# A change to a kernel

A Trainium2 kernel in raw Bass. Each change is traced through the code before it is run; then its result is given, and at the end why.

## The inputs

From the reference program:

~~~python
D_MODEL = 1024
BATCH = 1
SEQ = 128
DEPTH = 2
DEC_BATCH = 1
DEC_SEQ = 512
PAST_LEN = 256
GRID_W = 64
N_EVEN = (DEPTH + 1) // 2
N_ODD = DEPTH // 2
N_MOD = 9
D_FF = 2816
EPS = 1e-6
ROPE_BASE = 10000.0
NEG = -1e30
MLA_HEADS = 8
MLA_NOPE = 64
MLA_ROPE = 32
MLA_QK = MLA_NOPE + MLA_ROPE
MLA_V = 64
MLA_Q_LORA = 256
MLA_KV_LORA = 128
M_HEADS = 4
M_DK = 64
M_DV = 128
M_CHUNK = 128
S_HEADS = 16
S_KV_HEADS = 4
S_GROUP = S_HEADS // S_KV_HEADS
S_HEAD_DIM = 64
S_WINDOW = 128
S_BLOCK = 128
DENSE_Q_BLOCK = 128
DENSE_SWEEP_KEYS = 2048
EVEN_SPLITS = (MLA_Q_LORA, MLA_KV_LORA, MLA_ROPE, M_HEADS * M_DK, M_HEADS * M_DK, M_HEADS * M_DV, M_HEADS * M_DV, 4 * M_HEADS)
EVEN_SPLIT_IDX = tuple(int(v) for v in np.cumsum(EVEN_SPLITS)[:-1])
EVEN_IN = sum(EVEN_SPLITS)
EVEN_MIX = MLA_HEADS * MLA_V + M_HEADS * M_DV
ODD_IN = (S_HEADS + 2 * S_KV_HEADS) * S_HEAD_DIM
ODD_MIX = S_HEADS * S_HEAD_DIM
kernel_name = 'hybrid_mla_mlstm_swa_flow_step'
~~~

The reference program's inputs, by name, type and shape:

~~~text
x_prompt: float32 [1, 128, 1024]
x_sample: float32 [1, 512, 1024]
cache_mla_ckv: float32 [1, 1, 256, 128]
cache_mla_krope: float32 [1, 1, 256, 32]
state_mlstm_C: float32 [1, 1, 2, 4, 64, 128]
state_mlstm_n: float32 [1, 1, 2, 4, 64]
state_mlstm_m: float32 [1, 1, 2, 4]
cache_swa_k: float32 [1, 1, 4, 256, 64]
cache_swa_v: float32 [1, 1, 4, 256, 64]
c: float32 [1, 1024]
c_ctx: float32 [1024]
ada_w: float32 [2, 1024, 9216]
ada_b: float32 [2, 9216]
norm_g: float32 [2, 6, 1024]
ffn_w_gate: float32 [2, 2, 1024, 2816]
ffn_w_up: float32 [2, 2, 1024, 2816]
ffn_w_down: float32 [2, 2, 2816, 1024]
even_w_in: float32 [1, 1024, 1968]
mla_g_qa: float32 [1, 256]
mla_g_kva: float32 [1, 128]
mla_w_qb: float32 [1, 256, 768]
mla_w_kvb: float32 [1, 128, 1024]
mlstm_gate_b: float32 [1, 16]
mlstm_g_out: float32 [1, 512]
even_w_out: float32 [1, 1024, 1024]
odd_w_in: float32 [1, 1024, 1536]
swa_sink: float32 [1, 16]
odd_w_out: float32 [1, 1024, 1024]
~~~

## The kernel

This version passes the check below. Parts that the changes do not touch are left out, as marked.

~~~python
from contextlib import ExitStack
import concourse.bass as bass
from concourse import mybir
F32 = mybir.dt.float32
F32R = mybir.dt.float32r
BF16 = mybir.dt.bfloat16
ACT = mybir.ActivationFunctionType
ALU = mybir.AluOpType
AX = mybir.AxisListType
P = 128
D = 1024
KT = D // P
CTX, LAT = 128, 512
T = CTX + LAT
TH = T // 2
PAST = 256
FF = 2816
FT = FF // P
NMOD = 9
# ... lines 20 to 22 left out
MLA_QK = NOPE + ROPE
M_HEADS, M_DK, M_DV = 4, 64, 128
CHUNKS = T // P
S_HEADS, KV_HEADS, HEAD = 16, 4, 64
KEYS = CTX + PAST + LAT
# ... lines 28 to 35 stand in the diff
    for lay in range(2):
        out = []
        for h in range((MLA_HEADS, KV_HEADS)[lay]):
            for ns in (((-1, 0),), ((-1, 0), (1,), (2,), (3,)))[lay]:
                step = []
# ... lines 41 to 52 left out
def build(nc, io, upto=6):
    with ExitStack() as ctx:
        def sb(name, shape, dt=F32):
            return ctx.enter_context(nc.sbuf_tensor(name, shape, dt))
        def sem(name):
            return ctx.enter_context(nc.semaphore(name))
        xT = sb("xT", [P, KT, T])
# ... lines 60 to 62 left out
        ones = sb("ones", [P, P])
        eps_col = sb("eps_col", [P, 1])
        mods = sb("mods", [P, 2 * NMOD * KT, 2])
# ... lines 66 to 68 left out
        neg_sink = sb("neg_sink", [P, 2 * S_HEADS])
        gains = sb("gains", [P, 8])
        row_bias = sb("row_bias", [P, 3])
        m_in = sb("m_in", [P, 8])
        one_col = sb("one_col", [P, 1])
        ident = sb("ident", [P, P])
        causal = sb("causal", [P, 2, P])
        ones_r = sb("ones_r", [P, P], F32R)
        ident_b = sb("ident_b", [P, P], BF16)
        causal_b = sb("causal_b", [P, 2, 4, P], BF16)
        sink_half = sb("sink_half", [P, 3, 64])
# ... lines 80 to 98 stand in the diff
            hx_lo = fsb("hx_lo", [P, KT, T], F32R)
            tmp = fsb("tmp", [P, 2, T])
            silu_g = tmp
# ... lines 102 to 107 stand in the diff
            ssq = scope.enter_context(nc.sbuf_tensor("ssq", [P, T], F32))
        with ExitStack() as scope:
            def esb(name, shape, dt=F32, s=scope):
                return s.enter_context(nc.sbuf_tensor(name, shape, dt))
            for name in ("below_hx_hi", "below_hx_lo"):
# ... lines 113 to 160 left out
        with ExitStack() as scope:
            for name, shape in (("past_y", [P, KT, T]), ("past_sq", [P, 2, T]), ("past_ssq", [P, T])):
                scope.enter_context(nc.sbuf_tensor(name, shape, F32))
# ... lines 164 to 168 left out
        with ExitStack() as scope:
            scope.enter_context(nc.sbuf_tensor("hx_hi_mla", [P, KT // 2, T], F32))
# ... lines 171 to 174 left out
            scope.enter_context(nc.sbuf_tensor("hx_rest", [P, KT, T], F32))
            with ExitStack() as part:
                diag_e = part.enter_context(nc.sbuf_tensor("diag_e", [P, 4, 4, P], F32R))
            with ExitStack() as part:
                g_inter = part.enter_context(nc.sbuf_tensor("g_inter", [P, 2, LAT], F32))
                floor_m = part.enter_context(nc.sbuf_tensor("floor_m", [P, 2, LAT], F32))
        in_loaded, x_loaded, out_stored = sem("in_loaded"), sem("x_loaded"), sem("out_stored")
        mix_loaded, mix_loaded2, mix_loaded3 = sem("mix_loaded"), sem("mix_loaded2"), sem("mix_loaded3")
        const_ready, attn_const = sem("const_ready"), sem("attn_const")
# ... lines 184 to 193 stand in the diff
        xsq_ready, xsq_used, rstd_ready = sem("xsq_ready"), sem("xsq_used"), sem("rstd_ready")
        pre_ready, hxhi_ready, hx_ready = sem("pre_ready"), sem("hxhi_ready"), sem("hx_ready")
        proj_done = sem("proj_done")
        lora_sq, lora_sum, lora_rstd, lora_ready = sem("lora_sq"), sem("lora_sum"), sem("lora_rstd"), sem("lora_ready")
        built, built_act, built_dve = sem("built"), sem("built_act"), sem("built_dve")
        odd_swap, odd_rope = sem("odd_swap"), sem("odd_rope")
        rounded, s_ready, max_done = sem("rounded"), sem("s_ready"), sem("max_done")
        diag_ready, sink_arg, sink_exp, sink_ready = sem("diag_ready"), sem("sink_arg"), sem("sink_exp"), sem("sink_ready")
        st_ready, p_ready, pv_done = sem("st_ready"), sem("p_ready"), sem("pv_done")
        o_ready, o_scaled, ohi_done, o_done = sem("o_ready"), sem("o_scaled"), sem("ohi_done"), sem("o_done")
        gate_rows, gate_act, rows_ready = sem("gate_rows"), sem("gate_act"), sem("rows_ready")
        turn_ready, turn_act, ml_filled = sem("turn_ready"), sem("turn_act"), sem("ml_filled")
        m_ready, kq_ready, decay_arg, decay_ready = sem("m_ready"), sem("kq_ready"), sem("decay_arg"), sem("decay_ready")
        weigh_ready, gain_ready, state_ready = sem("weigh_ready"), sem("gain_ready"), sem("state_ready")
        numden_ready, head_done = sem("numden_ready"), sem("head_done")
# ... lines 209 to 215 stand in the diff
            chained[chain.name] = chained.get(chain.name, 0) + 1
# ... lines 217 to 222 stand in the diff
            return tile.rearrange("p (n t) -> p n t", n=2)
        def split_hi(act, c, slot, tiles, wait_used=True):
            act.wait_ge(raw_ready[slot], (c // 2) * 16 + 16 if isinstance(c, int) else c * 8 + (16 - 8 * slot))
            if wait_used:
                act.wait_ge(w_used, c - 1)
            nc.scalar.copy(w_hi[:, slot, 0:tiles * P], w_raw[:, slot, 0:tiles * P]).then_inc(hi_done, 1)
        def split_lo(dve, c, slot, tiles, wait_used=True):
            dve.wait_ge(hi_done, c + 1)
            if wait_used:
                dve.wait_ge(w_used, c - 1)
            nc.vector.tensor_tensor(w_lo[:, slot, 0:tiles * P], w_raw[:, slot, 0:tiles * P],
                                    w_hi[:, slot, 0:tiles * P], ALU.subtract).then_inc(lo_done, 1)
        def mod_col(layer, idx, k, cond_i):
            j = (layer * NMOD + idx) * KT + k
            return mods[:, j, cond_i:cond_i + 1]
        SUBS = []
        for layer in range(2):
            SUBS += [dict(kind="ffn", f=2 * layer, layer=layer, idx=0), dict(kind="mix", layer=layer, idx=3),
                     dict(kind="ffn", f=2 * layer + 1, layer=layer, idx=6)]
# ... lines 242 to 248 stand in the diff
            gu0 += FT if s["kind"] == "ffn" else 0
        block = ctx.enter_context(nc.Block())
        BUILD = [("kr", 0), ("gi", 0), ("gf", 0)]
        for h in range(MLA_HEADS):
# ... lines 253 to 278 left out
        def pe_attention(pe, layer):
# ... lines 280 to 346 left out
            def block_values(g, j):
# ... lines 348 to 359 left out
                out, last = ps[:, 6 + g["g"] % 2, 0:width], j == g["keys"] - 1
                cols = slice(64 * (h % 2), 64 * (h % 2) + P)
# ... lines 362 to 372 left out
            blocks = []
# ... lines 374 to 394 left out
        def act_attention(act, layer):
# ... lines 396 to 398 left out
            def round_output(g):
                act.wait_ge(o_scaled, g["g"] + 1)
                dst, src = mixed(hx_hi, g, outs)
# ... lines 402 to 443 left out
        def dve_attention(dve, layer):
# ... lines 445 to 447 left out
            def diagonal(out, column, slot, size=4):
                shape = (P, size, P)
# ... lines 450 to 474 left out
            def low_output(g):
                dve.wait_ge(ohi_done, g["g"] + 1)
                dst, src = mixed(hx_lo, g, outs)
                nc.vector.tensor_tensor(dst, src, mixed(hx_hi, g, outs)[0].bitcast(F32),
                                        ALU.subtract).then_inc(o_done, 1)
            def scaled_output(g):
                r, width, par = g["r"], g["size"] * P, g["g"] % 2
# ... lines 482 to 509 left out
        def pe_mixer(pe, s):
            if s["layer"] == 1:
# ... lines 512 to 526 left out
                last = SWA_GROUPS[-1]
# ... lines 528 to 591 left out
            def first(u):
# ... lines 593 to 615 left out
            for u, (head, d) in enumerate(ML_UNITS):
# ... lines 617 to 630 left out
                for b, (h, _, c) in enumerate(ml_blocks(ML_UNITS[u])):
                    cols = slice(b * P, (b + 1) * P)
                    for which in range(2):
                        part = slice(which * P, (which + 1) * P)
# ... lines 635 to 650 left out
        def act_mixer(act, s):
# ... lines 652 to 720 left out
            for h in range(M_HEADS):
                act.wait_ge(hm_f, h + 1)
                nc.scalar.copy(hx_hi[:, 4 + h, :], hm[:, h, :]).then_inc(hm_hi, 1)
        def dve_mixer(dve, s):
            if s["layer"] == 1:
                dve.wait_ge(proj_done, 16 + 12)
                dve.wait_ge(mix_loaded, 16 * (9 + 5))
                for t in range(10):
                    dve.wait_ge(odd_swap, t + 1)
                    nc.vector.tensor_tensor(turned[:, t % 2, :], ps[:, 4 + t % 4, :], rope_o[:, 1, :], ALU.mult)
                    link(dve, dve_chain, nc.vector.tensor_tensor(po[:, t, CTX:T], po[:, t, CTX:T], rope_o[:, 0, :], ALU.mult))
                    nc.vector.tensor_tensor(po[:, t, CTX:T], po[:, t, CTX:T], turned[:, t % 2, :],
                                            ALU.add).then_inc(odd_rope, 1)
                nc.vector.memset(v_new[:, :, :, 1, :], 1.0)
# ... lines 735 to 740 stand in the diff
                nc.vector.scalar_tensor_tensor(out=pa[:, j, :], in0=pa[:, j, :], scalar=gains[:, j:j + 1],
                                               in1=y[:, 3, :], op0=ALU.mult, op1=ALU.mult).then_inc(lora_ready, 1)
            nc.vector.scalar_tensor_tensor(out=ckv_keys[:, 0:CTX], in0=pa[:, 2, 0:CTX], scalar=gains[:, 2:3],
                                           in1=y[:, 4, 0:CTX], op0=ALU.mult, op1=ALU.mult)
            nc.vector.scalar_tensor_tensor(out=ckv_keys[:, CTX + PAST:KEYS], in0=pa[:, 2, CTX:T], scalar=gains[:, 2:3],
                                           in1=y[:, 4, CTX:T], op0=ALU.mult, op1=ALU.mult).then_inc(lora_ready, 1)
# ... lines 747 to 781 left out
            def seen(row, d, c):
                if d == 0:
                    return rows[0:M_HEADS, row, c * P:(c + 1) * P], rows[0:M_HEADS, row, (c + 1) * P - 1:(c + 1) * P]
                part = rows[32:32 + M_HEADS, row, c * P:(c + 1) * P]
# ... lines 786 to 817 left out
            def weights(u):
                (head, d), rs, blocks = ML_UNITS[u], ml_rows(ML_UNITS[u]), ml_blocks(ML_UNITS[u])
                dve.wait_ge(m_ready, u + 1)
                for b, (h, d_b, c) in enumerate(blocks):
                    cols, row = slice(b * P, (b + 1) * P), 32 * d_b + h
# ... lines 823 to 833 left out
                for b, (h, d_b, c) in enumerate(blocks):
                    last = (b + 1) * P - 1 if d_b == 0 else b * P
# ... lines 836 to 838 left out
            def states(u):
# ... lines 840 to 848 left out
                for j in range(3):
                    c, nxt = order[j], order[j + 1]
                    last = c * P - 1 if d == 0 else (c - 1) * P
# ... lines 852 to 894 left out
            for h in range(M_HEADS):
                dve.wait_ge(hm_hi, h + 1)
                nc.vector.tensor_tensor(hx_lo[:, 4 + h, :], hm[:, h, :], hx_hi[:, 4 + h, :].bitcast(F32),
                                        ALU.subtract).then_inc(mix_ready, 1)
        def sp_mixer_loads(sp, s):
            sp.wait_ge(w_used, s["chunk"])
            if s["layer"] == 0:
                sp.dma_start(w_qb[:], io["w_qb"]).then_inc(mix_loaded, 16)
                for h in range(MLA_HEADS):
                    sp.dma_start(kh[NOPE:MLA_QK, h, CTX:CTX + PAST], io["krope_old"]).then_inc(mix_loaded, 16)
            else:
                for e in range(2):
                    sp.dma_start(v_old[:, :, :, 2 * e, :], io["v_old"][:, e]).then_inc(mix_loaded, 16)
                for dst, name in ((k_old, "k_old"), (rope_o, "rope_o"), (swap_o, "swap_o")):
                    sp.dma_start(dst[:], io[name]).then_inc(mix_loaded, 16)
        def sp_mixer_loads2(sp, s):
            sp.wait_ge(w_used, s["chunk"] + 2 * s["tiles_in"])
            if s["layer"] == 0:
                for dst, name in ((rope_e, "rope_e"), (swap_e, "swap_e"), (pick_rows, "pick_rows"), (w_kvb, "w_kvb")):
                    sp.dma_start(dst[:], io[name]).then_inc(mix_loaded2, 16)
                sp.dma_start(ckv_keys[:, CTX:CTX + PAST], io["ckv_old"]).then_inc(mix_loaded2, 16)
                sp.wait_ge(lora_ready, 3)
                sp.dma_start(io["out_ckv"], ckv_keys[:, 0:CTX]).then_inc(out_stored, 16)
                sp.dma_start(io["out_krope"], pm[NOPE:MLA_QK, PM_GATES, 0:CTX]).then_inc(out_stored, 16)
                sp.wait_ge(o_done, len(MLA_GROUPS))
                sp.dma_start(onehot[0:ROWS], io["onehot"]).then_inc(mix_loaded3, 16)
                sp.dma_start(state0[:], io["state0"]).then_inc(mix_loaded3, 16)
                sp.wait_ge(head_done, len(ML_UNITS))
                sp.dma_start(io["out_state"], state_out[:]).then_inc(out_stored, 16)
                sp.dma_start(io["out_m"], m_in[0:ROWS, 6:7]).then_inc(out_stored, 16)
            else:
                sp.wait_ge(proj_done, 16 + 12)
# ... lines 927 to 958 stand in the diff
                            load(2 * b + (chunk + q), q, ffn_dn[f, b, q], 11)
                    chunk += 2 * KT
                else:
                    name = ("even", "odd")[s["layer"]]
                    for q in range(2):
                        load(chunk + q, q, io[name + "_in"][q], 8)
# ... lines 965 to 972 left out
                    with sp.Fori(1, KT // 2) as b:
                        for q in range(2):
                            load(2 * b + (chunk + q), q, io[name + "_out"][2 * b + q], 8)
                    chunk += KT
            for k in range(KT):
                sp.wait_ge(x_ready[k % 2], KT // 2 * (len(SUBS) - 1) + k // 2 + 1)
                sp.dma_start(io["y"][:, k, :], xT[:, k, :]).then_inc(out_stored, 16)
# ... lines 980 to 1018 stand in the diff
                def rms(count, sums, value):
                    act.wait_ge(sums, value)
                    link(act, act_chain, nc.scalar.activation(halves(rstd[:]), bank_pair(0), ACT.Ln,
                                                              bias=eps_col[:, 0:1], scale=1.0 / D))
                    nc.scalar.activation(rstd[:], rstd[:], ACT.Exp, scale=-0.5).then_inc(rstd_ready, 1)
                gate0 = (s["layer"] * NMOD + s["idx"] + 2) * KT
# ... lines 1025 to 1029 left out
                def squares(n):
                    for k in range(KT):
                        if n == 0:
                            act.wait_ge(x_loaded, 16 * KT)
                        else:
                            act.wait_ge(x_ready[k % 2], KT // 2 * (n - 1) + k // 2 + 1)
                        if KT * n + k >= 2:
                            act.wait_ge(xsq_used, KT * n + k - 1)
# ... lines 1038 to 1043 stand in the diff
                        last = nc.scalar.activation(hx_hi[:, k, a:b], tmp[:, k % 2, a:b], ACT.Identity,
                                                    bias=mod_col(s["layer"], s["idx"], k, ci))
                    last.then_inc(hxhi_ready, 1)
                if s["kind"] == "ffn":
                    g0 = s["gu0"]
                    def gu_block(m, par, next_tiles, chunk=chunk, g0=g0):
                        for q in (2, 3):
                            split_hi(act, 2 * m + (chunk + q), q % 2, next_tiles)
                        act.wait_ge(w_used, 2 * m + (chunk + 2))
                        nc.scalar.activation(halves(silu_g[:, par, :]), bank_pair(2 * par),
                                             ACT.Silu).then_inc(silu_done, 1)
                        act.wait_ge(mul_done, m + (g0 + 1))
                        nc.scalar.copy(halves(hh_hi[:, m, :]), bank_pair(2 * par + 1)).then_inc(hhi_done, 1)
                    with act.Fori(0, FT // 2 - 1) as i:
                        for par in range(2):
                            gu_block(2 * i + par, par, 8)
# ... lines 1060 to 1065 stand in the diff
                                split_hi(act, 2 * b + (chunk + q), q % 2, next_tiles)
                        act.wait_ge(w_used, 2 * b + (chunk + 2))
                        evacuate_gated(y, b, 2 * par, gate0)
                        act.wait_ge(ssq_done, b + ((KT + 1) * n + 1))
                        nc.scalar.activation(halves(sq[:, par, :]), bank_pair(2 * par),
# ... lines 1071 to 1105 left out
                            act.wait_ge(ssq_done, t + ((KT + 1) * n + 1))
                            nc.scalar.activation(halves(sq_m[:, t % 2, :]), bank_pair(2 * (b % 2) + q),
                                                 ACT.Square).then_inc(sq_ready, 1)
                    chunk += KT
# ... lines 1110 to 1116 stand in the diff
            chained[dve_chain.name] = 1
# ... lines 1118 to 1166 stand in the diff
                dve.wait_ge(rstd_ready, 2 * n + 1)
                def scaled(k):
                    if k >= 2:
                        dve.wait_ge(hx_ready, KT * n + k - 1)
                    for ci, (a, b) in enumerate(GROUPS):
                        last = nc.vector.scalar_tensor_tensor(out=tmp[:, k % 2, a:b], in0=xT[:, k, a:b],
                                                              scalar=mod_col(s["layer"], s["idx"] + 1, k, ci),
                                                              in1=rstd[:, a:b], op0=ALU.mult, op1=ALU.mult)
                    last.then_inc(pre_ready, 1)
                def low(k):
                    dve.wait_ge(hxhi_ready, KT * n + k + 1)
                    for ci, (a, b) in enumerate(GROUPS):
                        last = nc.vector.scalar_tensor_tensor(out=hx_lo[:, k, a:b], in0=tmp[:, k % 2, a:b],
# ... lines 1180 to 1182 left out
                    last.then_inc(hx_ready, 1)
                scaled(0)
                for k in range(1, KT):
                    scaled(k)
                    low(k - 1)
# ... lines 1188 to 1196 stand in the diff
                        dve.wait_ge(hhi_done, m + (g0 + 1))
# ... lines 1198 to 1208 stand in the diff
                        if next_tiles:
                            for q in (2, 3):
                                split_lo(dve, 2 * b + (chunk + q), q % 2, next_tiles)
                        dve.wait_ge(sq_ready, b + (KT * n + 1))
                        dve.wait_ge(ssq_done, b + ((KT + 1) * n + 1))
                        nc.vector.tensor_tensor(ssq[:], ssq[:], sq[:, par, :], ALU.add).then_inc(ssq_done, 1)
# ... lines 1215 to 1220 left out
                else:
# ... lines 1222 to 1227 left out
                    for b in range(KT // 2):
# ... lines 1229 to 1234 left out
                        for q in range(2):
# ... lines 1236 to 1238 left out
                            nc.vector.tensor_tensor(ssq_m[:], ssq_m[:], sq_m[:, t % 2, :], ALU.add).then_inc(ssq_done, 1)
# ... lines 1240 to 1242 left out
                def scaled_y(k):
                    nc.vector.tensor_tensor(yb[:, k, :], yb[:, k, :], rstd[:], ALU.mult).then_inc(y_scaled, 1)
                def added(k):
                    dve.wait_ge(y_scaled, KT * n + k + 1)
                    nc.vector.tensor_tensor(xT[:, k, :], xT[:, k, :], yb[:, k, :], ALU.add).then_inc(x_ready[0], 1)
# ... lines 1248 to 1252 left out
        def _(pool):
            for n, s in enumerate(SUBS):
# ... lines 1255 to 1258 left out
                    nc.gpsimd.memset(vaug[:, :, :, P:], 1.0).then_inc(ml_filled, 1)
                yb = y if s["kind"] == "ffn" else y_m
                for k in range(1, KT, 2):
                    pool.wait_ge(y_scaled, KT * n + k + 1)
                    nc.gpsimd.tensor_tensor(xT[:, k, :], xT[:, k, :], yb[:, k, :], ALU.add).then_inc(x_ready[1], 1)
# ... lines 1264 to 1299 stand in the diff
                for w, a in ((wh, hi), (wh, lo), (wl, hi)):
                    for h in range(2):
                        last = nc.tensor.matmul(ps[:, out_bank + h, 0:TH], w, a[:, k, h * TH:(h + 1) * TH],
                                                start=(start and w is wh and a is hi), stop=(stop and w is wl))
                return last
            def product(out_bank, q, hi, lo, k0, tiles, first, last_chunk):
                for t in range(tiles):
                    last = tile_product(out_bank, q, hi, lo, t, k0 + t, first and t == 0, last_chunk and t == tiles - 1)
                last.then_inc(w_used, 1)
            def first_products(chunk, ready):
                pe.wait_ge(lo_done, chunk + 2)
                for t in range(KT):
                    pe.wait_ge(*ready(t))
                    for q in range(2):
                        last = tile_product(2 * q, q, hx_hi, hx_lo, t, t, t == 0, t == KT - 1)
                        if t == KT - 1:
                            last.then_inc(w_used, 1)
            chunk = 0
            for si, s in enumerate(SUBS):
                n = si
                for k in range(KT):
                    pe.wait_ge(xsq_ready, KT * n + k + 1)
                    for h in range(2):
                        last = nc.tensor.matmul(ps[:, h, 0:TH], ones[:], tmp[:, k % 2, h * TH:(h + 1) * TH],
                                                start=(k == 0), stop=(k == KT - 1))
                    last.then_inc(xsq_used, 1)
                pe.wait_ge(rstd_ready, 2 * n + 1)
                if s["kind"] == "ffn":
                    g0 = s["gu0"]
                    def gu_block(m, par, wait_free=True, chunk=chunk, g0=g0, n=n):
                        for q in range(2):
                            pe.wait_ge(lo_done, 2 * m + (chunk + q + 1))
                            if q == 0 and wait_free:
                                pe.wait_ge(block_free, m + (g0 - 1))
                            product(4 * par + 2 * q, q, hx_hi, hx_lo, 0, 8, True, True)
# ... lines 1335 to 1364 left out
                    pe.wait_ge(proj_done, 16 * s["layer"] + 2 * s["tiles_in"])
# ... lines 1366 to 1381 left out
                for h in range(2):
                    last = nc.tensor.matmul(ps[:, h, 0:TH], ones[:], sums[:, h * TH:(h + 1) * TH],
                                            start=True, stop=True)
                last.then_inc(msq_ready, 1)
def lay_out(inp):
    import numpy as np
    f = {k: np.asarray(v) for k, v in inp.items()}
# ... lines 1389 to 1404 stand in the diff
    w = f["ffn_w_down"].reshape(4, 2, 11, P, KT, P).transpose(0, 4, 1, 3, 2, 5)
    out["ffn_dn"] = c(w).reshape(4, KT, 2, P, SLOT)
    def tiles(w):
        n = w.shape[1] // P
        return c(w.reshape(KT, P, n, P).transpose(2, 1, 0, 3)).reshape(n, P, KT * P)
# ... lines 1410 to 1496 left out
def kernel(**inputs):
# ... lines 1498 to 1501 left out
    io = {k[3:]: nc.dram_tensor(k, v.shape, mybir.dt.from_np(v.dtype), kind="ExternalInput").ap()
          for k, v in arrays.items()}
    for name, shape in OUTS.items():
        io[name] = nc.dram_tensor("res_" + name, shape, F32, kind="ExternalOutput").ap()
# ... lines 1506 to 1508 left out
~~~

## The check

Each version is built for the chip and then run in the instruction-level simulator with its race detector on. The run must end, and the outputs must be finite and agree with the reference within bounds. A version can fail by a data race, a semaphore race, a deadlock, NaN or inf, wrong values, a read of memory that it has not written, or a refusal by the build. The simulator fills memory that was never written with NaN and refuses most reads of bytes that still belong to an earlier tile.

## Change 1, to the kernel above

~~~diff
--- before.py
+++ after.py
@@ -28,8 +28,9 @@
 NEG = -1e30
 ROWS = 36
 PM_GATES, PM_Q, PM_K, PM_V, PM_O = 0, 1, 3, 5, 9
-ADA_GROUPS = 2 * NMOD * D // 512
-ADA_SLOTS = 4
+ADA_FIRST = 2 * KT
+ADA_RING = 5
+ADA_PLAN = {0: (0, 56, 16), 1: (56, 104, 16), 2: (104, 128, 12)}
 GROUPS = ((0, CTX), (CTX, T))
 def attention_plan(layer):
     steps, g, u, b = [], 0, 0, 0
@@ -80,19 +81,6 @@
         neg_m = sb("neg_m", [P, 4, 4], F32R)
         ps = ctx.enter_context(nc.psum_tensor("ps", [P, 8, 512], F32))
         with ExitStack() as scope:
-            def asb(name, shape, dt=F32):
-                return scope.enter_context(nc.sbuf_tensor(name, shape, dt))
-            cond = asb("cond", [P, KT, 2])
-            cond_silu = asb("cond_silu", [P, KT, 2])
-            cond_hl = asb("cond_hl", [P, KT, P], F32R)
-            mod_rows = asb("mod_rows", [P, 2, 512])
-            pick = asb("pick", [P, 2])
-            ada_bias = asb("ada_bias", [P, 2 * NMOD * KT, 2])
-            norm_g = asb("norm_g", [P, 2, 6, KT])
-            ada_raw = asb("ada_raw", [P, ADA_SLOTS, KT, 512])
-            ada_hi = asb("ada_hi", [P, 2, KT, 512], F32R)
-            ada_lo = asb("ada_lo", [P, 2, KT, 512], F32R)
-        with ExitStack() as scope:
             def fsb(name, shape, dt=F32):
                 return scope.enter_context(nc.sbuf_tensor(name, shape, dt))
             hx_hi = fsb("hx_hi", [P, KT, T], F32R)
@@ -102,6 +90,18 @@
             with ExitStack() as inner:
                 hh_hi = inner.enter_context(nc.sbuf_tensor("hh_hi", [P, FT, T], F32R))
                 hh_lo = inner.enter_context(nc.sbuf_tensor("hh_lo", [P, FT, T], F32R))
+                ada_top = inner.enter_context(nc.sbuf_tensor("ada_top", [P, 1, D], F32))
+            with ExitStack() as inner:
+                def hsb(name, shape):
+                    return inner.enter_context(nc.sbuf_tensor(name, shape, F32))
+                first_a = hsb("first_a", [P, 10, D])
+                ring_a = hsb("ring_a", [P, 3, D])
+                hsb("hh_hi_end", [P, 768])
+                first_b = hsb("first_b", [P, 10, D])
+                cond_b = hsb("cond_b", [P, 2, D])
+                ring_b = hsb("ring_b", [P, 1, D])
+                ada_bias = hsb("ada_bias", [P, 2 * NMOD * KT])
+                norm_g = hsb("norm_g", [P, 2, 6, KT])
         with ExitStack() as scope:
             y = scope.enter_context(nc.sbuf_tensor("y", [P, KT, T], F32))
             sq = scope.enter_context(nc.sbuf_tensor("sq", [P, 2, T], F32))
@@ -184,10 +184,10 @@
         act_chain, dve_chain = sem("act_chain"), sem("dve_chain")
         raw_ready = [sem("raw_ready0"), sem("raw_ready1")]
         hi_done, lo_done, w_used = sem("hi_done"), sem("lo_done"), sem("w_used")
-        cond_act, cond_ready = sem("cond_act"), sem("cond_ready")
-        ada_loaded = [sem(f"ada_loaded{q}") for q in range(ADA_SLOTS)]
-        ada_hi_done, ada_lo_done, ada_used = sem("ada_hi_done"), sem("ada_lo_done"), sem("ada_used")
-        row_ready, col_ready, mod_added, mods_ready = sem("row_ready"), sem("col_ready"), sem("mod_added"), sem("mods_ready")
+        cond_loaded, cond_ready, mods_ready = sem("cond_loaded"), sem("cond_ready"), sem("mods_ready")
+        first_loaded = [sem(f"first_loaded{q}") for q in range(4)]
+        ada_loaded = [sem(f"ada_loaded{q}") for q in range(ADA_RING)]
+        first_used, ada_used = sem("first_used"), sem("ada_used")
         silu_done, mul_done, hhi_done, block_free = sem("silu_done"), sem("mul_done"), sem("hhi_done"), sem("block_free")
         sq_ready, ssq_done, msq_ready, y_scaled = sem("sq_ready"), sem("ssq_done"), sem("msq_ready"), sem("y_scaled")
         x_ready = [sem("x_ready_even"), sem("x_ready_odd")]
@@ -209,7 +209,7 @@
         hm_sq, hm_sum, hm_ln, hm_rstd = sem("hm_sq"), sem("hm_sum"), sem("hm_ln"), sem("hm_rstd")
         hm_f, hm_hi, mix_ready = sem("hm_f"), sem("hm_hi"), sem("mix_ready")
         chained = {}
-        CONSTS = 9 * 16
+        CONSTS = 5 * 16
         N_OUT = 4 * (upto > 1) + (upto > 4)
         MLA_GROUPS, SWA_GROUPS = [sum(attention_plan(layer), []) for layer in range(2)]
         def link(eng, chain, ins):
@@ -217,6 +217,16 @@
             ins.then_inc(chain, 1)
             eng.wait_ge(chain, chained[chain.name])
         ada_w, ffn_gu, ffn_dn = io["ada_w"], io["ffn_gu"], io["ffn_dn"]
+        def ada_first(j):
+            return first_a[:, j, :] if j < 10 else first_b[:, j - 10, :]
+        def ada_ring(n):
+            r = n % ADA_RING
+            return ring_a[:, r, :] if r < 3 else (ring_b, ada_top)[r - 3][:, 0, :]
+        def ada_share(f, m):
+            lo, hi, blocks = ADA_PLAN.get(f, (0, 0, 1))
+            if m >= blocks:
+                return range(0)
+            return range(lo + (hi - lo) * m // blocks, lo + (hi - lo) * (m + 1) // blocks)
         def bank_pair(i):
             return ps[:, 2 * i:2 * i + 2, 0:TH]
         def halves(tile):
@@ -242,7 +252,7 @@
         SUBS = SUBS[:upto]
         chunk0, gu0 = 0, 0
         for s in SUBS:
-            s.update(chunk=chunk0, gu0=gu0)
+            s.update(chunk=chunk0, gu0=gu0, n=SUBS.index(s))
             s["tiles_in"] = {"ffn": FT, "mix": 8 if s["layer"] == 0 else 6}[s["kind"]]
             s["blocks_out"] = KT if s["kind"] == "ffn" else KT // 2
             chunk0 += 2 * (s["tiles_in"] + s["blocks_out"])
@@ -735,6 +745,8 @@
                 nc.vector.memset(v_old[:, :, :, 1, :], 1.0)
                 dve_attention(dve, 1)
                 return
+            dve.wait_ge(in_loaded, CONSTS)
+            nc.vector.tensor_scalar(neg_sink[:, S_HEADS:], neg_sink[:, 0:S_HEADS], -HEAD ** 0.5, None, ALU.mult)
             nc.vector.memset(vtok[:, :, :, 1, :], 1.0)
             dve.wait_ge(lora_rstd, 1)
             for j in range(2):
@@ -927,32 +939,54 @@
                 sp.dma_start(io["out_kv"], po[:, 8:12, 0:CTX]).then_inc(out_stored, 16)
         @block.sync
         def _(sp):
-            for dst, name in ((cond, "cond"), (norm_g, "norm_g"), (ada_bias, "ada_b"), (pick, "pick"),
-                              (neg_sink[:, 0:S_HEADS], "sinks"), (gains, "gains"), (row_bias, "row_bias"), (ident, "ident"),
-                              (causal, "causal")):
-                sp.dma_start(dst if name == "sinks" else dst[:], io[name]).then_inc(in_loaded, 16)
+            def load_cond():
+                for dst, name in ((cond_b, "cond"), (ada_bias, "ada_b"), (norm_g, "norm_g")):
+                    sp.dma_start(dst[:], io[name]).then_inc(cond_loaded, 16)
+            def load_ada(n, wait=True):
+                if wait and n >= ADA_RING:
+                    sp.wait_ge(ada_used, n - ADA_RING + 1)
+                sp.dma_start(ada_ring(n), ada_w[ADA_FIRST + n]).then_inc(ada_loaded[n % ADA_RING], 16)
+            load_cond()
+            for j in range(ADA_FIRST):
+                if j == 4:
+                    for k in range(KT):
+                        sp.dma_start(xT[:, k, :], io["x"][:, k, :]).then_inc(x_loaded, 16)
+                sp.dma_start(ada_first(j), ada_w[j]).then_inc(first_loaded[j // 4], 16)
             def load(c, slot, src, tiles, wait=True):
                 if wait:
                     sp.wait_ge(lo_done, c - 1)
                 sp.dma_start(w_raw[:, slot, 0:tiles * P], src).then_inc(raw_ready[slot], 16)
-            for q in range(ADA_SLOTS):
-                sp.dma_start(ada_raw[:, q], ada_w[q]).then_inc(ada_loaded[q], 16)
-            for k in range(KT):
-                sp.dma_start(xT[:, k, :], io["x"][:, k, :]).then_inc(x_loaded, 16)
-            with sp.Fori(1, ADA_GROUPS // ADA_SLOTS) as i:
-                for q in range(ADA_SLOTS):
-                    sp.wait_ge(ada_lo_done, 8 * i + (2 * q - 6))
-                    sp.dma_start(ada_raw[:, q], ada_w[4 * i + q]).then_inc(ada_loaded[q], 16)
+            for q in range(2):
+                load(q, q, ffn_gu[0, 0, q], 8, wait=False)
+            for dst, name in ((neg_sink[:, 0:S_HEADS], "sinks"), (gains[:], "gains"), (row_bias[:], "row_bias"),
+                              (ident[:], "ident"), (causal[:], "causal")):
+                sp.dma_start(dst, io[name]).then_inc(in_loaded, 16)
             chunk = 0
             for s in SUBS:
                 if s["kind"] == "ffn":
                     f = s["f"]
-                    if chunk == 0:
-                        for q in range(2):
-                            load(q, q, ffn_gu[f, 0, q], 8, wait=False)
-                    with sp.Fori(int(chunk == 0), FT) as b:
-                        for q in range(2):
-                            load(2 * b + (chunk + q), q, ffn_gu[f, b, q], 8)
+                    if f in ADA_PLAN:
+                        lo, hi, blocks = ADA_PLAN[f]
+                        if f:
+                            for q in range(2):
+                                load(chunk + q, q, ffn_gu[f, 0, q], 8)
+                            sp.wait_ge(x_ready[0], KT // 2 * s["n"])
+                            sp.wait_ge(x_ready[1], KT // 2 * s["n"])
+                            load_cond()
+                        for n in range(lo, lo + ADA_RING):
+                            load_ada(n, wait=False)
+                        for b in range(1, FT + 2):
+                            if b < FT:
+                                for q in range(2):
+                                    load(2 * b + (chunk + q), q, ffn_gu[f, b, q], 8)
+                            if b >= 2:
+                                for n in ada_share(f, b - 2):
+                                    if n + ADA_RING < hi:
+                                        load_ada(n + ADA_RING)
+                    else:
+                        with sp.Fori(0, FT) as b:
+                            for q in range(2):
+                                load(2 * b + (chunk + q), q, ffn_gu[f, b, q], 8)
                     chunk += 2 * FT
                     with sp.Fori(0, KT) as b:
                         for q in range(2):
@@ -980,39 +1014,10 @@
             sp.wait_ge(out_stored, 16 * (KT + N_OUT))
         @block.scalar
         def _(act):
-            act.wait_ge(in_loaded, CONSTS)
-            act.wait_ge(const_ready, 1)
-            nc.scalar.copy(ones_r[:], ones[:]).then_inc(attn_const, 1)
-            nc.scalar.copy(ident_b[:], ident[:]).then_inc(attn_const, 1)
-            for i in range(4):
-                nc.scalar.copy(causal_b[:, :, i, :], causal[:]).then_inc(attn_const, 1)
-            nc.scalar.activation(cond_silu[:], cond[:], ACT.Silu).then_inc(cond_act, 1)
-            act.wait_ge(cond_act, 1)
-            act.wait_ge(cond_ready, 1)
-            nc.scalar.copy(cond_hl[:, :, 0:2], cond_silu[:]).then_inc(cond_act, 1)
-            def ada_split(g, q, peeled=False):
-                act.wait_ge(ada_loaded[q], 16 if peeled else 4 * g + (16 - 4 * q))
-                if not (peeled and q < 2):
-                    act.wait_ge(ada_used, g - 1)
-                for e in range(2):
-                    ks = slice(4 * e, 4 * e + 4)
-                    nc.scalar.copy(ada_hi[:, q % 2, ks, :], ada_raw[:, q, ks, :]).then_inc(ada_hi_done, 1)
-            def ada_rows(g, q, peeled=False):
-                act.wait_ge(ada_used, g + 1)
-                if not (peeled and q < 2):
-                    act.wait_ge(col_ready, g - 1)
-                nc.scalar.copy(mod_rows[:, q % 2, :], ps[:, q % 2, :]).then_inc(row_ready, 1)
-            for q in range(ADA_SLOTS):
-                ada_split(q, q, peeled=True)
-                if q:
-                    ada_rows(q - 1, q - 1, peeled=True)
-            with act.Fori(1, ADA_GROUPS // ADA_SLOTS) as i:
-                for q in range(ADA_SLOTS):
-                    ada_split(4 * i + q, q)
-                    ada_rows(4 * i + (q - 1), (q - 1) % 4)
-            ada_rows(ADA_GROUPS - 1, 3)
-            for q in range(2):
-                split_hi(act, q, q, 8, wait_used=False)
+            def silu_cond(i):
+                act.wait_ge(cond_loaded, 48 * (i + 1))
+                nc.scalar.activation(cond_b[:], cond_b[:], ACT.Silu).then_inc(cond_ready, 1)
+            silu_cond(0)
             chunk = 0
             for si, s in enumerate(SUBS):
                 n = si
@@ -1038,6 +1043,11 @@
                         nc.scalar.activation(tmp[:, k % 2, :], xT[:, k, :], ACT.Square).then_inc(xsq_ready, 1)
                 squares(n)
                 rms(2 * n, xsq_used, KT * (n + 1))
+                if n == 0:
+                    for q in range(2):
+                        split_hi(act, q, q, 8, wait_used=False)
+                if s["kind"] == "ffn" and 0 < s["f"] < len(ADA_PLAN):
+                    silu_cond(s["f"])
                 for k in range(KT):
                     act.wait_ge(pre_ready, KT * n + k + 1)
                     for ci, (a, b) in enumerate(GROUPS):
@@ -1060,6 +1070,13 @@
                     gu_block(FT - 2, 0, 8)
                     gu_block(FT - 1, 1, 11)
                     chunk += 2 * FT
+                    if n == 0:
+                        act.wait_ge(in_loaded, CONSTS)
+                        nc.scalar.copy(ones_r[:], ones[:]).then_inc(attn_const, 1)
+                        nc.scalar.copy(ident_b[:], ident[:]).then_inc(attn_const, 1)
+                        for i in range(4):
+                            nc.scalar.copy(causal_b[:, :, i, :], causal[:]).then_inc(attn_const, 1)
+                    act.wait_ge(mods_ready, min(s["f"], 2) + 2)
                     def dn_block(b, par, next_tiles, chunk=chunk, n=n, gate0=gate0):
                         if next_tiles:
                             for q in (2, 3):
@@ -1110,7 +1127,6 @@
                 rms(2 * n + 1, msq_ready, n + 1)
         @block.vector
         def _(dve):
-            nc.vector.memset(cond_hl[:].bitcast(F32), 0.0).then_inc(cond_ready, 1)
             nc.vector.memset(ones[:], 1.0).then_inc(const_ready, 1)
             nc.vector.memset(eps_col[:], EPS).then_inc(const_ready, 1)
             nc.vector.memset(sink_half[:], 0.0).then_inc(dve_chain, 1)
@@ -1118,49 +1134,41 @@
             dve.wait_ge(dve_chain, 1)
             nc.vector.memset(sink_half[:, 1, :], 1.0)
             nc.vector.memset(one_col[:], 1.0).then_inc(const_ready, 1)
-            dve.wait_ge(cond_act, 2)
-            nc.vector.tensor_tensor(cond_hl[:, :, 2:4], cond_silu[:], cond_hl[:, :, 0:2].bitcast(F32),
-                                    ALU.subtract).then_inc(cond_ready, 1)
-            def ada_split(g, q):
-                for e in range(2):
-                    dve.wait_ge(ada_hi_done, 2 * g + (e + 1))
-                    ks = slice(4 * e, 4 * e + 4)
-                    nc.vector.tensor_tensor(ada_lo[:, q % 2, ks, :], ada_raw[:, q, ks, :],
-                                            ada_hi[:, q % 2, ks, :].bitcast(F32), ALU.subtract).then_inc(ada_lo_done, 1)
-            def ada_add(g, q):
-                dve.wait_ge(col_ready, g + 1)
-                cols = ps[:, 2 + q % 2, 0:8].rearrange("p (j c) -> p j c", c=2)
-                nc.vector.tensor_tensor(mods[:, bass.ds(4 * g, 4), :], cols, ada_bias[:, bass.ds(4 * g, 4), :],
-                                        ALU.add).then_inc(mod_added, 1)
-            dve.wait_ge(in_loaded, CONSTS)
-            for q in range(ADA_SLOTS):
-                ada_split(q, q)
-                if q >= 2:
-                    ada_add(q - 2, q)
-            with dve.Fori(1, ADA_GROUPS // ADA_SLOTS) as i:
-                for q in range(ADA_SLOTS):
-                    ada_split(4 * i + q, q)
-                    ada_add(4 * i + (q - 2), q)
-            for q in range(2):
-                ada_add(ADA_GROUPS - 2 + q, q)
+            def ada_column(tile, j, used):
+                for ci in range(2):
+                    ins = nc.vector.scalar_tensor_tensor(out=tile, in0=tile, scalar=1.0, in1=cond_b[:, ci, :],
+                                                         op0=ALU.mult, op1=ALU.mult, accum_out=mods[:, j, ci:ci + 1])
+                ins.then_inc(used, 1)
+            def ada_step(n):
+                dve.wait_ge(ada_loaded[n % ADA_RING], (n // ADA_RING + 1) * 16)
+                ada_column(ada_ring(n), ADA_FIRST + n, ada_used)
+            def finished(layer, sub, first, last):
+                j = (layer * NMOD + 3 * sub) * KT
+                cols = slice(j + first * KT, j + last * KT)
+                shape = (P, (last - first) * KT, 2)
+                link(dve, dve_chain, nc.vector.tensor_tensor(mods[:, cols, :], mods[:, cols, :],
+                                                             ada_bias[:, cols].unsqueeze(2).broadcast_to(shape), ALU.add))
+                for ci in range(2):
+                    if first <= 1 < last:
+                        c = slice(j + KT, j + 2 * KT)
+                        ins = nc.vector.scalar_tensor_tensor(out=mods[:, c, ci], in0=mods[:, c, ci], scalar=1.0,
+                                                             in1=norm_g[:, layer, 2 * sub, :], op0=ALU.add, op1=ALU.mult)
+                    if last == 3:
+                        c = slice(j + 2 * KT, j + 3 * KT)
+                        ins = nc.vector.scalar_tensor_tensor(out=mods[:, c, ci], in0=mods[:, c, ci],
+                                                             scalar=1.0 if sub == 1 else 0.5,
+                                                             in1=norm_g[:, layer, 2 * sub + 1, :],
+                                                             op0=ALU.mult, op1=ALU.mult)
+                return ins
+            dve.wait_ge(cond_ready, 1)
+            for j in range(ADA_FIRST):
+                dve.wait_ge(first_loaded[j // 4], 64)
+                ada_column(ada_first(j), j, first_used)
+            dve.wait_ge(first_used, ADA_FIRST)
+            finished(0, 0, 0, 2).then_inc(mods_ready, 1)
+            dve.wait_ge(mods_ready, 1)
             for q in range(2):
                 split_lo(dve, q, q, 8, wait_used=False)
-            dve.wait_ge(mod_added, ADA_GROUPS)
-            nc.vector.tensor_scalar(neg_sink[:, S_HEADS:], neg_sink[:, 0:S_HEADS], -HEAD ** 0.5, None, ALU.mult)
-            for layer in range(2):
-                for sub in range(3):
-                    for ci in range(2):
-                        j = (layer * NMOD + 3 * sub + 1) * KT
-                        last = nc.vector.scalar_tensor_tensor(out=mods[:, j:j + KT, ci], in0=mods[:, j:j + KT, ci],
-                                                              scalar=1.0, in1=norm_g[:, layer, 2 * sub, :],
-                                                              op0=ALU.add, op1=ALU.mult)
-                        j += KT
-                        last = nc.vector.scalar_tensor_tensor(out=mods[:, j:j + KT, ci], in0=mods[:, j:j + KT, ci],
-                                                              scalar=1.0 if sub == 1 else 0.5,
-                                                              in1=norm_g[:, layer, 2 * sub + 1, :],
-                                                              op0=ALU.mult, op1=ALU.mult)
-            last.then_inc(mods_ready, 1)
-            dve.wait_ge(mods_ready, 1)
             chunk = 0
             for si, s in enumerate(SUBS):
                 n = si
@@ -1188,9 +1196,11 @@
                 low(KT - 1)
                 if s["kind"] == "ffn":
                     g0 = s["gu0"]
-                    def gu_block(m, par, next_tiles, chunk=chunk, g0=g0):
-                        for q in (2, 3):
-                            split_lo(dve, 2 * m + (chunk + q), q % 2, next_tiles)
+                    def gu_block(m, par, next_tiles, chunk=chunk, g0=g0, between=()):
+                        split_lo(dve, 2 * m + (chunk + 2), 0, next_tiles)
+                        for j in between:
+                            ada_step(j)
+                        split_lo(dve, 2 * m + (chunk + 3), 1, next_tiles)
                         dve.wait_ge(silu_done, m + (g0 + 1))
                         nc.vector.tensor_tensor(bank_pair(2 * par + 1), bank_pair(2 * par + 1),
                                                 halves(silu_g[:, par, :]), ALU.mult).then_inc(mul_done, 1)
@@ -1198,11 +1208,33 @@
                         nc.vector.tensor_tensor(halves(hh_lo[:, m, :]), bank_pair(2 * par + 1),
                                                 halves(hh_hi[:, m, :]).bitcast(F32),
                                                 ALU.subtract).then_inc(block_free, 1)
-                    with dve.Fori(0, FT // 2 - 1) as i:
-                        for par in range(2):
-                            gu_block(2 * i + par, par, 8)
-                    gu_block(FT - 2, 0, 8)
-                    gu_block(FT - 1, 1, 11)
+                    if s["f"] in ADA_PLAN:
+                        if s["f"]:
+                            dve.wait_ge(cond_ready, s["f"] + 1)
+                        for m in range(FT):
+                            share = ada_share(s["f"], m)
+                            gu_block(m, m % 2, 8 if m < FT - 1 else 11, between=share[0:2])
+                            for j in share[2:]:
+                                ada_step(j)
+                            if m + 1 == ADA_PLAN[s["f"]][2]:
+                                dve.wait_ge(ada_used, ADA_PLAN[s["f"]][1])
+                                if s["f"] == 0:
+                                    finished(0, 0, 2, 3)
+                                    finished(0, 1, 0, 3)
+                                    ins = finished(0, 2, 0, 3)
+                                elif s["f"] == 1:
+                                    finished(1, 0, 0, 3)
+                                    ins = finished(1, 1, 0, 3)
+                                else:
+                                    ins = finished(1, 2, 0, 3)
+                                ins.then_inc(mods_ready, 1)
+                                dve.wait_ge(mods_ready, s["f"] + 2)
+                    else:
+                        with dve.Fori(0, FT // 2 - 1) as i:
+                            for par in range(2):
+                                gu_block(2 * i + par, par, 8)
+                        gu_block(FT - 2, 0, 8)
+                        gu_block(FT - 1, 1, 11)
                     chunk += 2 * FT
                     nc.vector.memset(ssq[:], 0.0).then_inc(ssq_done, 1)
                     def dn_block(b, par, next_tiles, chunk=chunk, n=n):
@@ -1264,36 +1296,6 @@
         @block.tensor
         def _(pe):
             pe.wait_ge(const_ready, 2)
-            pe.wait_ge(cond_ready, 2)
-            def ada_products(g, q, peeled=False):
-                if not (peeled and q < 2):
-                    pe.wait_ge(row_ready, g - 1)
-                for k in range(KT):
-                    if k % 4 == 0:
-                        pe.wait_ge(ada_lo_done, 2 * g + (k // 4 + 1))
-                    for part in (ada_hi, ada_lo):
-                        last = nc.tensor.matmul(ps[:, q % 2, :], cond_hl[:, k, :], part[:, q % 2, k, :],
-                                                start=(k == 0 and part is ada_hi),
-                                                stop=(k == KT - 1 and part is ada_lo))
-                last.then_inc(ada_used, 1)
-            def ada_columns(g, q, peeled=False):
-                pe.wait_ge(row_ready, g + 1)
-                if not (peeled and q < 2):
-                    pe.wait_ge(mod_added, g - 1)
-                for j in range(4):
-                    last = nc.tensor.matmul(ps[:, 2 + q % 2, 2 * j:2 * j + 2], mod_rows[:, q % 2, j * P:(j + 1) * P],
-                                            pick[:], start=True, stop=True)
-                last.then_inc(col_ready, 1)
-            for q in range(ADA_SLOTS):
-                ada_products(q, q, peeled=True)
-                if q:
-                    ada_columns(q - 1, q - 1, peeled=True)
-            with pe.Fori(1, ADA_GROUPS // ADA_SLOTS) as i:
-                for q in range(ADA_SLOTS):
-                    ada_products(4 * i + q, q)
-                    ada_columns(4 * i + (q - 1), (q - 1) % 4)
-            ada_columns(ADA_GROUPS - 1, 3)
-            pe.wait_ge(mod_added, ADA_GROUPS)
             def tile_product(out_bank, q, hi, lo, t, k, start, stop):
                 wh = w_hi[:, q, t * P:(t + 1) * P]
                 wl = w_lo[:, q, t * P:(t + 1) * P]
@@ -1389,16 +1391,11 @@
     c = np.ascontiguousarray
     x = np.concatenate([f["x_prompt"][0], f["x_sample"][0]], 0)
     out = {"x": c(x.T.reshape(KT, P, T).transpose(1, 0, 2))}
-    out["cond"] = c(np.stack([f["c_ctx"], f["c"][0]], -1).reshape(KT, P, 2).transpose(1, 0, 2))
+    out["cond"] = c(np.broadcast_to(np.stack([f["c_ctx"], f["c"][0]]), (P, 2, D)))
     out["norm_g"] = c(f["norm_g"].reshape(2, 6, KT, P).transpose(3, 0, 1, 2))
-    b = f["ada_b"].reshape(2 * NMOD * KT, P).T
-    out["ada_b"] = c(np.stack([b, b], -1))
-    pick = np.zeros((P, 2), np.float32)
-    pick[[0, 2], 0] = 1
-    pick[[1, 3], 1] = 1
-    out["pick"] = pick
-    w = f["ada_w"].reshape(2, KT, P, ADA_GROUPS // 2, 512).transpose(0, 3, 2, 1, 4)
-    out["ada_w"] = c(w).reshape(ADA_GROUPS, P, KT, 512)
+    out["ada_b"] = c(f["ada_b"].reshape(2 * NMOD * KT, P).T)
+    w = f["ada_w"].reshape(2, D, NMOD * KT, P).transpose(0, 2, 3, 1)
+    out["ada_w"] = c(w).reshape(2 * NMOD * KT, P, D)
     def gu(w):
         return w.reshape(4, KT, P, FT, P).transpose(0, 3, 2, 1, 4)
     out["ffn_gu"] = c(np.stack([gu(f["ffn_w_gate"]), gu(f["ffn_w_up"])], 2)).reshape(4, FT, 2, P, 1024)
~~~

### Trace

1. The diff, hunk by hunk.
- Constants: ADA_FIRST = 16, ADA_RING = 5, ADA_PLAN {0: (0,56,16), 1: (56,104,16), 2: (104,128,12)}.
- SBUF: the old ada scope goes. `ada_top` follows `hh_lo`; a sibling scope lays `first_a`, `ring_a`, `first_b`, `cond_b`, `ring_b`, `ada_bias`, `norm_g` over `hh_hi`/`hh_lo`.
- Semaphores: cond_loaded, cond_ready, first_loaded[4], ada_loaded[5], first_used, ada_used, mods_ready. CONSTS becomes 80.
- Helpers `ada_first`, `ada_ring`, `ada_share`; `s["n"]`.
- `neg_sink` scaling moves into the layer 0 mixer on DVE.
- SP: new load order, with ring loads inside the gate/up loop.
- ACT: Silu on `cond_b`, constant copies after the first gate/up loop, a mods_ready wait.
- DVE: `ada_column`, `ada_step`, `finished`, interleaved with `gu_block`.
- PE: the ada products and columns go.
- lay_out: cond broadcast to P partitions, ada_w as [144, P, D], ada_b without the pair.

2. Counts. There are 2*9*8 = 144 columns. The first 16 are layer 0 indices 0 and 1. Ring n = 0..55 gives columns 16..71, 56..103 gives 72..119, and 104..127 gives 120..143. `finished` covers layer 0 gate 0 and subs 1, 2 at f = 0, layer 1 subs 0, 1 at f = 1, and layer 1 sub 2 at f = 2. Each is computed before the sub that uses it.

3. Overlay bytes. `hh_hi` is 22*640*4 = 56320. `first_a` 40960 + `ring_a` 12288 + 3072 = 56320, so `first_b` starts exactly at `hh_lo`. Then 40960 + 8192 + 4096 + 576 + 384 = 54208, inside `hh_lo`. A block of hh is 2560 bytes, so `ring_a` and `cond_b` begin at block 16. `ada_top` raises the feed-forward peak by 4096 bytes. The lines for `w_raw` and its neighbours are left out, so the total cannot be formed.

4. Can hh block 16 overwrite a live ring slot? At f = 0 the last share is m = 15, then `dve.wait_ge(ada_used, 56)`, `finished` and a mods_ready wait follow. ACT writes `hh_hi[:, 16]` only after `act.wait_ge(mul_done, m + (g0 + 1))`, which DVE increments later. For f = 2 the shares end at m = 11. That hazard is excluded.

5. Loads. Each first_loaded semaphore gets four DMAs, 64, and DVE waits for 64. Ring n = 5 waits `ada_used` >= 1 and reuses slot 0, whose reader is n = 0; DVE then waits ada_loaded[0] >= 32. At n = 55 the value is (11 + 1)*16 = 192. At the f = 1 start, n = 56..60 load without a ring wait, but after `x_ready` 4*2 = 8 on both semaphores; the slots are 1, 2, 3, 4, 0, and DVE waited for all 56 uses before that. Order holds.

6. Could SP and DVE wait on each other? In trip b, SP first loads the two chunks of block b, then the ring entries five ahead of share b-2. DVE in block m = 0 splits chunks 2 and 3 and runs share 0, ring 0..2 (56*1//16 = 3), all preloaded. Share 1 is 3..6, and entries 5 and 6 are loaded at b = 2, after the uses of their slots in share 0. Chunks 4 and 5, loaded at b = 2 ahead of them, need lo_done 3 and 4, reached in block 0. No cycle appears here.

7. ACT at the start. `cond_loaded` 48 covers three DMAs. `rms` reads `eps_col` without its own const_ready wait, but it waits for `xsq_used`, which PE increments after `pe.wait_ge(const_ready, 2)`. The constant copies wait for in_loaded 80, and five DMAs increment it. `ones` is ordered through the same PE path.

8. The new DVE core. The lines are:
`for ci in range(2):`
`ins = nc.vector.scalar_tensor_tensor(out=tile, in0=tile, scalar=1.0, in1=cond_b[:, ci, :], ... accum_out=mods[:, j, ci:ci + 1])`
`ins.then_inc(used, 1)`.
Take j = 0, with tile = `first_a[:, 0, :]`, 1024 fp32 values. At ci = 0 the instruction reads W and writes W*c0 into the same bytes, with the sum to mods[:, 0, 0]. At ci = 1 the next instruction reads `tile` again. Which value does it see, and what orders the two?

9. Between the two there is neither a semaphore increment nor a wait: `then_inc` hangs only on the second. The Trainium skill's VectorE page says that the drain between Vector instructions does not make a same-engine read-after-write safe, and that AWS's compiler treats one as needing a semaphore. Does this kernel need it for equal shapes too? In `rms`, the Ln into `rstd` passes through `link` before `rstd` is read in place; `scaled_y` and `added`, both on DVE, are separated by `dve.wait_ge(y_scaled, ...)`; even the two `sink_half` memsets have `dve.wait_ge(dve_chain, 1)` between them. `ada_column` has no such guard. The write of `tile` at ci = 0 and the read and write at ci = 1 are therefore unordered, in all 144 columns.

10. The values are at fault as well. If the first instruction finishes in time, the second computes sum(W*c0*c1), not sum(W*c1), so the latent condition's modulation is wrong. That fault would be finite and would show only in the output comparison.

11. Remaining places. In `finished`, the bias add goes through `link` before the in-place multiplications, and the ci = 0 and ci = 1 writes touch different elements. The first columns are closed by `dve.wait_ge(first_used, ADA_FIRST)`. `mods[:, cols, :]` with a bias broadcast over the last dim has equal shapes, (P, n*8, 2). All operands are SBUF fp32 starting at partition 0. ada_w transposed to (layer, column block, p, D) matches the row-wise dot product, and cond_b [P, 2, D] matches too. The moved `neg_sink` write waits for in_loaded; its layer 1 consumer comes a sub later, in lines left out. Whether the mixer's output stores finish before `load_cond` at f = 1 depends on placements and lines not printed.

12. Weighing. The in-place pair in `ada_column` is met at j = 0, before any output exists, and it is unordered on every schedule. The wrong product of both conditions sits behind it and would be seen only at the end. Waits, ring slots and the overlay check out. The forecast is a data race reported on the `first_a` tile between two consecutive Vector instructions, with wrong values as the second candidate.

Verdict before the run: it fails with a data race (chance of passing: 4 in 100).

### Result

The version failed with a data race.

~~~text
RaceCondition: Single-core race (core 0)
READ(first_a) without proper synchronization with prior op WRITE(first_a) which is DVE instruction #6, but this READ is only synchronized with DVE instructions through #3.
Prior Instruction I-3303 : DVE TensorScalarPtr wait:S[first_loaded0]>=64 out=[dt.float32@first_a_set:[[10240, 128], [1, 1024]], dt.float32@mods_set:[[288, 128], [1, 1]]] in=[dt.float32@first_a_set:[[10240, 128], [1, 1024]], 1, dt.float32@cond_b_set:[[2048, 128], [1, 1024]]] op0=AluOpType.mult reverse0=False op1=AluOpType.mult reverse1=False apply_transpose=False is_tensor_scalar_addr=False is_scalar_tensor_tensor=True is_tensor_tensor_scan=False negate_second_output=False 
Current Instruction I-3304 : DVE TensorScalarPtr out=[dt.float32@first_a_set:[[10240, 128], [1, 1024]], dt.float32@mods_set+1:[[288, 128], [1, 1]]] in=[dt.float32@first_a_set:[[10240, 128], [1, 1024]], 1, dt.float32@cond_b_set+1024:[[2048, 128], [1, 1024]]] op0=AluOpType.mult reverse0=False op1=AluOpType.mult reverse1=False apply_transpose=False is_tensor_scalar_addr=False is_scalar_tensor_tensor=True is_tensor_tensor_scan=False negate_second_output=False  update:S[first_used]++1
~~~

## Trying a fix

Steps 8 to 10 found it. I-3303 and I-3304 are the two trips of `ada_column` for j = 0; the second reads `first_a` behind DVE #6, ordered only through #3. Order alone would leave step 10's product; an intact tile needs separate scratch, whose reuse needs ordering too.

~~~diff
--- before.py
+++ after.py
@@ -30,5 +30,5 @@
 PM_GATES, PM_Q, PM_K, PM_V, PM_O = 0, 1, 3, 5, 9
 ADA_FIRST = 2 * KT
-ADA_RING = 5
+ADA_RING = 4
 ADA_PLAN = {0: (0, 56, 16), 1: (56, 104, 16), 2: (104, 128, 12)}
 GROUPS = ((0, CTX), (CTX, T))
@@ -222,5 +222,5 @@
         def ada_ring(n):
             r = n % ADA_RING
-            return ring_a[:, r, :] if r < 3 else (ring_b, ada_top)[r - 3][:, 0, :]
+            return ring_a[:, r, :] if r < 3 else ring_b[:, 0, :]
         def ada_share(f, m):
             lo, hi, blocks = ADA_PLAN.get(f, (0, 0, 1))
@@ -1136,7 +1136,9 @@
             nc.vector.memset(one_col[:], 1.0).then_inc(const_ready, 1)
             def ada_column(tile, j, used):
-                for ci in range(2):
-                    ins = nc.vector.scalar_tensor_tensor(out=tile, in0=tile, scalar=1.0, in1=cond_b[:, ci, :],
+                for ci, out in enumerate((ada_top[:, 0, :], tile)):
+                    ins = nc.vector.scalar_tensor_tensor(out=out, in0=tile, scalar=1.0, in1=cond_b[:, ci, :],
                                                          op0=ALU.mult, op1=ALU.mult, accum_out=mods[:, j, ci:ci + 1])
+                    if ci == 0:
+                        link(dve, dve_chain, ins)
                 ins.then_inc(used, 1)
             def ada_step(n):
~~~

Trip 0 now writes `ada_top` and leaves the tile intact; `link` orders each reuse of the scratch. No SBUF is added. The ring falls to four slots, but no share exceeds four entries, so entries for share m need only uses of share m-1 or earlier, and no cycle forms. The main risk is a hidden fault at f = 1, where `load_cond`, the ring loads and the scratch overwrite mixer tiles whose placements are left out. Chance of passing: 70 in 100.

The patched version passed the check.

The pass bears out that the first product in `ada_top` keeps the tile intact and that `link` orders the scratch; the patched version was not run on a chip. It cures both faults. `link` waits inside each column, before a second product that does not need it; a wait before the next column would do. It gives up the fifth ring slot, so SP loads at most four entries ahead. The risk at f = 1, which rested on left-out placements, did not show.

## Why change 1 failed

The deciding rule is on the Trainium skill's VectorE page: the drain between Vector instructions does not make a same-engine read-after-write safe. Before the change the column sums held no such unguarded pair: the PE formed the columns, `ada_lo` was written apart from `ada_raw`, and `dve.wait_ge(mod_added, ADA_GROUPS)` stood before `mods` was read in place.

A chip would be harmed. With the write landed, the latent modulation is wrong by the code's arithmetic. Whether an equal-shaped read can be stale there is not run.

The trace in hindsight. The forecast was right, by the real cause: steps 8 and 9 found the unguarded pair.

Step 2 is false in "Each is computed before the sub that uses it": gate 0 of layer 0, columns 16..23, is finished inside sub 0, and `act.wait_ge(mods_ready, min(s["f"], 2) + 2)` guards its use. Step 11 is false in "comes a sub later": the layer 0 mixer is `SUBS[1]` and the layer 1 mixer `SUBS[4]`, three later.

Step 10's second fault is real by arithmetic, was not reached in the failing run, and is gone from the patched version. Steps 3 and 11 left space and output stores to unprinted lines; the patched version's pass settles both for the check only.

To carry over. When a vector loop reuses a loaded tile for several products, check whether an earlier trip's `out` overwrites the input of a later one, and whether a semaphore wait separates that write from the read. A wait would cure the ordering but not the lost input.
